# A change to a kernel

A Trainium2 kernel in raw Bass. Each change is traced through the code before it is run; then its result is given, and at the end why.

## The inputs

From the reference program:

~~~python
D_MODEL = 1024
BATCH = 1
SEQ = 512
DEPTH = 1
HGRN_EXPAND = 128
HGRN_WIDTH = D_MODEL
HGRN_HEADS = HGRN_WIDTH // HGRN_EXPAND
HGRN_HEAD_V = HGRN_WIDTH // HGRN_HEADS
HGRN_CHUNK = 16
POOL_WINDOWS = (2, 4, 8, 16)
POOL_GROUPS = len(POOL_WINDOWS)
POOL_WIDTH = D_MODEL
POOL_GROUP_DIM = POOL_WIDTH // POOL_GROUPS
D_FF = 4 * D_MODEL
IN_COLS = 4 * HGRN_WIDTH + POOL_WIDTH + 2 * D_MODEL
DEEPNORM_ALPHA = (2.0 * DEPTH) ** 0.25
DEEPNORM_BETA = (8.0 * DEPTH) ** -0.25
LN_EPS = 1e-5
RMS_EPS = 1e-6
DEPTH_2 = 2
HEAD_DIM = 64
FOX_HEADS = 8
RET_HEADS = 8
FOX_WIDTH = FOX_HEADS * HEAD_DIM
RET_WIDTH = RET_HEADS * HEAD_DIM
EVEN_MIX_WIDTH = FOX_WIDTH + RET_WIDTH
FOX_Q_BLOCK = 128
RET_CHUNK = 128
EVEN_SIZES = (FOX_WIDTH, FOX_WIDTH, FOX_WIDTH, FOX_HEADS, RET_WIDTH, RET_WIDTH, RET_WIDTH, EVEN_MIX_WIDTH)
EVEN_IN = sum(EVEN_SIZES)
EVEN_SPLITS = tuple(int(v) for v in np.cumsum(EVEN_SIZES)[:-1])
NSA_HEADS = 16
NSA_KV_GROUPS = 4
N_BRANCH = 3
CMP_BLOCK = 32
def setup_inputs(seed=0):
    out = dict(first_inputs(seed))
    for name, value in second_inputs(seed + 1).items():
        if name != "x":
            out[name + "_2"] = value
    return out
def setup_inputs(seed=0):
    import zlib
    import numpy as np
    out = dict(_drawn_inputs(seed))
    spreads = {}
    factors = {'lb_logits': 5.079,
     'hgrn_norm_g': 6.294,
     'pool_scale': 3.667,
     'even_b_f_2': 41.875,
     'even_gn_g_2': 2.906,
     'odd_norm_g_2': 3.447,
     'odd_b_gate_2': 7.003,
     'odd_pe_k_2': 8.0,
     'odd_pe_v_2': 3.591}
    for name, (base, spread) in spreads.items():
        noise = np.random.default_rng([zlib.crc32(name.encode()), seed]).standard_normal(out[name].shape)
        drawn = base * np.exp(spread * noise) if base else spread * noise
        out[name] = __import__('jax').numpy.asarray(drawn.astype(out[name].dtype))
    for name, factor in factors.items():
        out[name] = (out[name] * factor).astype(out[name].dtype)
    return out
~~~

## The kernel

This version passes the check below. Parts that the changes do not touch are left out, as marked.

~~~python
from contextlib import ExitStack
import numpy as np
import concourse.bass as bass
from concourse import mybir
F32 = mybir.dt.float32
U32 = mybir.dt.uint32
F16 = mybir.dt.float16
BF16 = mybir.dt.bfloat16
ALU = mybir.AluOpType
ACT = mybir.ActivationFunctionType
AX_X = mybir.AxisListType.X
RMAX = bass.bass_isa.ReduceOp.max
P = 128
SEQ = 512
DM = 1024
TT = SEQ // P
KC = DM // P
SLOTW = 256
NSLOT = 3
NHIGH = 3
# ... lines 21 to 26 left out
HD = 64
# ... lines 28 to 71 left out
    tok = (np.arange(TT)[None, :] * P + p[:, None])[:, :, None]
# ... lines 73 to 84 left out
    up = np.exp(lg[:, None] * pos[None, :])
    dn = np.exp(-lg[:, None] * pos[None, :]) * HD ** -0.5
# ... lines 87 to 96 left out
def build(nc, a, out):
# ... lines 98 to 100 left out
    with ctx:
# ... lines 102 to 105 left out
        wring = sb("wring", [P, NSLOT, KC, SLOTW])
        whigh = sb("whigh", [P, NHIGH, KC, SLOTW], F16)
# ... lines 108 to 138 left out
        bank = ctx.enter_context(nc.psum_tensor("bank", [P, 8, SEQ], F32))
        ps = [bank[:, i, :] for i in range(8)]
        SA, SB = ps[0:4], ps[4:8]
        block = ctx.enter_context(nc.Block())
        stream = []
        PAIRED = {"o1", "dn3", "oe", "oo"}
        def cols(w, c0, n=SLOTW):
            return w[:, c0:c0 + n].rearrange("(k p) n -> p k n", p=P)
        def add(key, w, c0, n, tiles=2):
            for i, c in enumerate(range(0, n, SLOTW)):
                m = min(SLOTW, n - c)
                last = 15 if key in PAIRED and i == 2 else tiles * (i + 1)
                stream.append((key, cols(w, c0 + c, m), m, last))
        W = a["w_in"][0]
# ... lines 153 to 163 left out
        MLP = [("up", 0), ("up", 1), ("dn", 0), ("up", 2), ("dn", 1), ("up", 3), ("dn", 2), ("dn", 3)]
# ... lines 165 to 169 left out
        W = a["even_w_in_2"][0]
# ... lines 171 to 179 left out
        W = a["odd_w_in_2"][0]
        add("kc", W, 1024, 256)
        add("vc", W, 1280, 256)
        def first_layer(x, i):
            rows = a[f"odd_w{x}1_2"][0][1024 * i:1024 * i + 1024, :]
            stream.append((f"c{x}{i}", rows.rearrange("(k p) n -> p k n", p=P), SLOTW, 1))
        add("ks", W, 1536, 256)
        first_layer("k", 0)
        add("kw", W, 2048, 256)
        first_layer("k", 1)
        add("vs", W, 1792, 256, 4)
# ... lines 191 to 198 stand in the diff
                 "kr", "vr", "ze", "kc", "vc", "ks", "kw", "vs", "vw", "gl", "qo", "zo"}
        split_slots = [i for i, (key, *_) in enumerate(stream) if key in SPLIT]
        NSPLIT = len(split_slots)
        wexp = sb("wexp", [P, NSPLIT])
        wsc = sb("wsc", [P, NSPLIT])
        winv = sb("winv", [P, NSPLIT])
        INPUTS = ("tr0", "gated", "ln1", "rms_e", "rms_o")
# ... lines 206 to 211 left out
        invq = sb("invq", [P, 12])
# ... lines 213 to 219 left out
        def first_slot(key):
            return slot_at(key, 0)
        def slot_at(key, slot):
            return [i for i, (k, *_) in enumerate(stream) if k == key][slot]
        def split_index(key, slot=0):
            return split_slots.index(slot_at(key, slot))
        def undo(key, slot):
            n = split_index(key, slot)
            return winv[:, n:n + 1]
        QSLOTS = {key: at for key, at in (("q", 0), ("qf", 4), ("qo", 6))}
# ... lines 230 to 235 left out
        consts_in = sem("consts_in")
        NCONST = 0
        w_in = [sem(f"w_in{j}") for j in range(NSLOT)]
# ... lines 239 to 243 left out
        mlp = [(f"{x}{b}", {"up": 8, "dn": 16}[x]) for x, b in MLP]
        counted = {}
        for s, kind, stages in (
# ... lines 247 to 253 stand in the diff
                               ("vw", 4), ("qo", 8)]),
            (dve_read, "_ev", [("tr0", 8), ("wp", 8), ("q", 8), ("wa", 8), ("o1", 16),
                               *[x for x in mlp if x[0][0] == "d"], ("qr", 4),
                               ("kr", 4), ("ze", 8), ("oe", 16), ("gl", 1), ("zo", 8), ("oo", 16)]),
        ):
            n = 0
            for stage, results in stages:
                counted[stage + kind] = (s, n)
                n += results
        def s_(name):
            if name in counted:
                return counted[name][0]
            if name not in S:
                S[name] = sem(name)
            return S[name]
        def n_(name, n):
            return n + (counted[name][1] if name in counted else 0)
        def counter():
            counts = {}
            def own(s):
                counts[s] = counts.get(s, 0) + 1
                return counts[s]
            return own
        const_loads = [
# ... lines 278 to 303 left out
        xhalves = halves(xT[:, :, :])
# ... lines 305 to 318 left out
        a2 = [slab[2][:, 0:4, :], slab[2][:, 4:8, :]]
        kdup = [slab[3][:, 0:4, :], slab[3][:, 4:8, :]]
# ... lines 321 to 365 left out
        SCORE_SLOTS, PROB_SLOTS, TURNED_SLOTS = 2, 4, 4
# ... lines 367 to 371 left out
        def probs(i, e, w):
            slot = 2 * (i % PROB_SLOTS) + e
# ... lines 374 to 382 left out
        def _(sp):
            for t in range(TT):
                sp.dma_start(res[:, t, :], a["x"][0, t * P:(t + 1) * P, :]).then_inc(x_in[t], 16)
                if t == 0:
                    sp.dma_start(ident[:, :], cd["ident"]).then_inc(ident_in, 16)
            for i, (_, src, n, _) in enumerate(stream):
                if i >= NSLOT:
# ... lines 390 to 395 stand in the diff
                dst, src = gain[name]
                pool.dma_start(dst, src.to_broadcast([P, DM]).rearrange("p (a n) -> p a n", a=2)).then_inc(s_(name + "_gain"), 16)
# ... lines 398 to 447 left out
        def _(pe):
            at = [0]
            def slot(key):
# ... lines 451 to 466 left out
            def feat(name, nm, src, banks, first=0, late=None, nlate=1, before=None):
                if late:
                    (xh, xl), w = src, [slot(name), slot(name)]
                    for chunks in (range(KC - nlate), range(KC - nlate, KC)):
                        for n in range(4):
                            if chunks[0] > 0 and n == 0:
                                pe.wait_ge(*late)
                            (wh, wl), ww, bank = w[n // 2], slice(n % 2 * P, n % 2 * P + P), banks[n][:, :]
                            for k in chunks:
                                pe.matmul(bank, wh[:, k, ww], xh[:, k, :], start=k == 0, stop=False)
                                pe.matmul(bank, wh[:, k, ww], xl[:, k, :], start=False, stop=False)
                                mm = pe.matmul(bank, wl[:, k, ww], xh[:, k, :], start=False, stop=k == KC - 1)
                            if chunks[0] > 0:
                                mm.then_inc(s_(name + "_mm"), 1)
                    first = 4
# ... lines 482 to 491 stand in the diff
                for k in range(KC):
                    if name in SPLIT:
                        (wh, wl), (xh, xl) = w, src
                        width = bank.shape[-1]
                        pe.matmul(bank, xh[:, k, tt], wh[:, k, 0:width], start=k == 0, stop=False)
                        pe.matmul(bank, xh[:, k, tt], wl[:, k, 0:width], start=False, stop=False)
# ... lines 498 to 500 left out
                mm.then_inc(s_(name + "_mm"), 1)
            def tok(name, nslots, src, banks, width=SLOTW, late=None, nlate=1, between=None):
                if late:
                    w = slot(name)
                    for chunks in (range(KC - nlate), range(KC - nlate, KC)):
                        for t in range(TT):
                            if between and chunks[0] == 0 and t == 1:
                                between()
                            if chunks[0] > 0 and t == 0:
                                pe.wait_ge(*late)
                            for k in chunks:
                                mm = pe.matmul(banks[t][:, 0:width], src[:, k, t * P:(t + 1) * P], w[:, k, :],
                                               start=k == 0, stop=k == KC - 1)
                            if chunks[0] > 0:
                                mm.then_inc(s_(name + "_mm"), 1)
                for s in range(1 if late else 0, nslots):
                    w = slot(name)
                    for t in range(TT):
                        n = s * TT + t
                        if n >= 4:
                            pe.wait_ge(s_(name + "_ev"), n_(name + "_ev", n - 3))
                        if between and not late and n == 2:
                            between()
                        tok_tile(name, w, t, src, banks[n % 4][:, 0:width])
# ... lines 525 to 566 left out
            def hgrn_scores(h):
                b = h % 2
                K = [side[:, 9 * b + i, :] for i in range(5)]
# ... lines 570 to 699 left out
            def turn_hidden(x):
                pe.wait_ge(s_("hid_tok"), x + 1)
                for m in range(2):
                    mm = pe.transpose(hidden_turned(x)[:, m * NG * NC:(m + 1) * NG * NC], htok[x][:, m * P:(m + 1) * P],
                                      ident[0:NG * NC, 0:NG * NC])
                mm.then_inc(s_("cmp_t"), 1)
            def second_layer(x):
                if x == 0:
                    pe.wait_ge(s_("nsa_in"), NSA_IN)
                pe.wait_ge(s_("hid_there"), x + 1)
                if x == 0:
                    for o in range(2):
                        for m in range(2):
                            mm = pe.matmul(SA[2][o * HD:o * HD + HD, 0:NG * NC], w2[0][:, m, :], hid[0][:, m, :],
                                           start=m == 0, stop=m == 1)
                else:
                    for g in range(NG):
                        for m in range(2):
                            mm = pe.matmul(SA[3][0:NC, g * HD:(g + 1) * HD], hid[1][:, m, g * NC:(g + 1) * NC], w2[1][:, m, :],
                                           start=m == 0, stop=m == 1)
                mm.then_inc(s_("cmp_mm"), 1)
# ... lines 721 to 746 left out
                turn_tile("tr0", res, ps, t)
# ... lines 748 to 796 left out
            for i, (kind, b) in enumerate(MLP):
                banks = (SA, SB)[i % 2]
                if i >= 2:
                    before, bb = MLP[i - 2]
# ... lines 801 to 814 left out
            feat_tile("fl", w, 0, xhalves, SA[0][0:8, :], width=8)
# ... lines 816 to 831 left out
            pe.wait_ge(s_("yr"), 2)
# ... lines 833 to 855 stand in the diff
            pe.wait_ge(s_("qo_ev"), n_("qo_ev", 8))
            pe.wait_ge(s_("zo_ev"), n_("zo_ev", 8))
# ... lines 858 to 864 stand in the diff
            assert at[0] == len(stream)
        @block.scalar
        def _(act):
            own = counter()
            def ev(name, n, dst, func=ACT.Copy, bank=None, **kw):
                act.wait_ge(s_(name + "_mm"), n_(name + "_mm", n + 1))
                act.activation(dst, bank, func, **kw).then_inc(s_(name + "_ev"), 1)
                act.wait_ge(s_(name + "_ev"), own(s_(name + "_ev")))
            def root(name, kind, t):
# ... lines 874 to 876 left out
                act.activation(stat[:, t, c:c + 1], stat[:, t, c:c + 1], ACT.Sqrt, bias=eps[:, e:e + 1],
                               scale=sc).then_inc(s_(name + "_r"), 1)
            def squares(name, t, x):
                act.wait_ge(s_(x), t + 1)
                act.activation(scr[:, 0:2, :].rearrange("p a n -> p (a n)"), res[:, t, :], ACT.Square,
# ... lines 882 to 887 stand in the diff
                    if key and t == 2:
                        high(slot_at(key, 0))
# ... lines 890 to 893 left out
                        root(rms, "rms", t)
# ... lines 895 to 900 stand in the diff
                        turned(rms or ln, banks, t)
            def turned(name, banks, t):
                c = INPUTS.index(name)
                act.wait_ge(s_("x_scale"), c + 1)
                for h in range(2):
                    n = 2 * t + h
                    act.wait_ge(s_(name + "_mm"), n_(name + "_mm", n + 1))
                    act.activation(xhalves[0][:, 4 * h:4 * h + 4, t * P:(t + 1) * P],
                                   banks[n % len(banks)][:, :].rearrange("p (j n) -> p j n", j=4), ACT.Copy,
                                   scale=xsc[:, c:c + 1]).then_inc(s_("x_high"), 1)
            split_before = set()
            def high(i):
                if i < len(stream) and stream[i][0] in SPLIT and i not in split_before:
                    split_before.add(i)
                    n, m = split_slots.index(i), stream[i][2]
                    if n >= NHIGH:
                        key, _, _, results = stream[split_slots[n - NHIGH]]
                        act.wait_ge(s_(key + "_mm"), n_(key + "_mm", results))
                    act.wait_ge(s_("w_scale"), n + 1)
                    act.activation(whigh[:, n % NHIGH, :, 0:m], wring[:, i % NSLOT, :, 0:m], ACT.Copy,
# ... lines 921 to 926 stand in the diff
                e, sc = (0, 1.0) if kind == "ln" else (1, 1.0 / DM)
                act.activation(v, v, ACT.Ln, bias=eps[:, e:e + 1], scale=sc).then_inc(act_chain, 1)
# ... lines 929 to 939 stand in the diff
                    period("pool", m // 2)
# ... lines 941 to 946 stand in the diff
                act.wait_ge(s_("lb_e"), own(s_("lb_e")))
            for m in range(8):
# ... lines 949 to 959 stand in the diff
                act.wait_ge(s_("q_mm"), n_("q_mm", m + 1))
                if m >= 2:
# ... lines 962 to 972 stand in the diff
                if h < HEADS_H:
                    if h >= 1:
                        act.wait_ge(s_("hg_k1"), h)
                    act.activation(scr[:, 0, :], kT[:, h, :], ACT.Ln, bias=lbt[:, 3, h:h + 1],
                                   scale=lbt[:, 4, h:h + 1]).then_inc(s_("hg_lf"), 1)
                if h >= 2:
# ... lines 979 to 981 left out
                    act.activation(scr[:, 5, :], SB[1][:, :], ACT.Ln, bias=eps[:, 1:2], scale=1.0 / P).then_inc(s_("hg_ln"), 1)
                if h < HEADS_H:
                    act.wait_ge(s_("hg_G"), h + 1)
                    act.activation(scr[:, 2, :], scr[:, 1, :], ACT.Exp).then_inc(s_("hg_e"), 1)
                    act.activation(scr[:, 0, :], scr[:, 1, :], ACT.Exp, scale=-1.0).then_inc(s_("hg_e"), 1)
# ... lines 987 to 989 left out
            def hgrn_copies(h):
# ... lines 991 to 1002 left out
                act.activation(prob[:, p0 + 2, 3 * P:4 * P], bank[:, 3 * P:4 * P], ACT.Copy).then_inc(s_("hg_eva"), 1)
                act.wait_ge(s_("hg_eva"), own(s_("hg_eva")))
                act.wait_ge(s_("hg_lvl"), r + 3)
                act.activation(prob[:, p0 + 1, 2 * P:4 * P], SA[(r + 2) % 4][:, 0:2 * P], ACT.Copy).then_inc(s_("hg_eva"), 1)
# ... lines 1007 to 1013 left out
            first_og = first_slot("og")
# ... lines 1015 to 1020 stand in the diff
                    ev("og", h, gateT[:, h, :], ACT.Sigmoid, bank=SB[2][:, :], scale=undo("og", h // 2))
                if h <= HEADS_H:
                    high(first_og + h + 1)
                if h >= 2:
                    act.wait_ge(s_("gate_x"), h - 1)
# ... lines 1026 to 1034 stand in the diff
            def hidden_high(b, q):
                act.wait_ge(s_("hid_scale"), b + 1)
                if b >= 2:
                    act.wait_ge(s_(f"dn{b - 2}_mm"), n_(f"dn{b - 2}_mm", 16))
                x, (high_half, _) = hidden(b)
                rows = slice(2 * q, 2 * q + 2)
                act.activation(high_half[:, rows, :], x[:, rows, :], ACT.Copy, scale=xsc[:, HIDDEN + b:HIDDEN + b + 1]).then_inc(s_("hid_high"), 1)
            for i, (kind, b) in enumerate(MLP):
                split_behind = {1: 0, 2: 1, 4: 2, 6: 3}.get(i)
                if kind == "up":
                    for m in range(8):
                        if m % 2 == 0:
                            period(f"up{b}", m // 2)
                        if m >= 2:
                            act.wait_ge(s_(f"hid{b}"), m - 1)
# ... lines 1050 to 1055 stand in the diff
                    for m in range(4):
                        period(f"dn{b}", m)
# ... lines 1058 to 1080 stand in the diff
            act.wait_ge(s_("fl_ev"), own(s_("fl_ev")))
            act.wait_ge(s_("fl_ev"), n_("fl_ev", 1))
            act.activation(frow[1], frow[0], ACT.Abs).then_inc(act_chain, 1)
            act.wait_ge(act_chain, own(act_chain))
            act.activation(frow[1], frow[1], ACT.Exp, scale=-1.0).then_inc(act_chain, 1)
            act.wait_ge(act_chain, own(act_chain))
            act.activation(frow[1], frow[1], ACT.Ln, bias=eps[0:8, 3:4]).then_inc(s_("fl_ln"), 1)
# ... lines 1088 to 1100 stand in the diff
                if m % 2 == 0:
                    period("ze", m // 2)
                act.wait_ge(s_("ze_mm"), n_("ze_mm", m + 1))
                if m >= 2:
# ... lines 1105 to 1110 stand in the diff
                    if i >= TURN_LAG:
# ... lines 1112 to 1115 left out
                        for e in range(2):
                            act.wait_ge(s_(n + f"_tp{e}"), s + 1)
                            act.activation(turned_probs(s, e)[:, 0:w], TPB[e][:, 0:w], ACT.Copy).then_inc(s_(n + f"_te{e}"), 1)
                    if i < N:
                        w = (steps[i][2] + 1) * P
                        act.wait_ge(s_(n + "_dm"), i + 1)
                        for e in range(2):
                            if i >= PROB_SLOTS:
                                act.wait_ge(s_(n + f"_tp{e}"), i - PROB_SLOTS + 1)
                            act.activation(probs(i, e, w), scores(i, e)[:, 0:w], ACT.Exp, scale=-1.0, bias=pair_stat(tmin, i, e),
                                           accum_out=pair_stat(tsum, i, e)).then_inc(s_(n + "_ex"), 1)
# ... lines 1127 to 1145 left out
            for h in range(8):
                for j in range(TT):
# ... lines 1148 to 1150 left out
                    act.activation(pT(h)[:, j, j * P:], SA[j][:, j * P:], ACT.Copy).then_inc(s_("rt_ea"), 1)
# ... lines 1152 to 1155 left out
                    pair_stats((h - 3) // 2)
# ... lines 1157 to 1183 stand in the diff
                act.activation(hsig[x], hidden_of(x), ACT.Sigmoid).then_inc(s_("hid_sg"), 1)
                act.wait_ge(s_("hid_sg"), own(s_("hid_sg")))
            def hidden_copy(x):
# ... lines 1187 to 1225 stand in the diff
            for m in range(8):
                if m % 2 == 0:
                    period("zo", m // 2)
                act.wait_ge(s_("zo_mm"), n_("zo_mm", m + 1))
                if m >= 2:
# ... lines 1231 to 1236 stand in the diff
                    act.activation(csc[g % 2], csc[g % 2], ACT.Exp, scale=-1.0).then_inc(s_("cs_e"), 1)
                    act.wait_ge(s_("cs_e"), own(s_("cs_e")))
                if g >= 1:
                    for hg in range(4):
                        n = 4 * (g - 1) + hg
                        act.wait_ge(s_("ct_mm"), n + 1)
                        act.activation(pcmp(n), SB[n % 4][0:NC, :], ACT.Copy).then_inc(s_("ct_ev"), 1)
# ... lines 1244 to 1247 left out
        def _(dve):
# ... lines 1249 to 1280 left out
            measured, split_before = set(), set()
            def measure(i):
                if i < len(stream) and stream[i][0] in SPLIT and i not in measured:
                    measured.add(i)
# ... lines 1285 to 1298 stand in the diff
                    dve.wait_ge(s_("w_scale"), own(s_("w_scale")))
            def low(i):
                if i < len(stream) and stream[i][0] in SPLIT and i not in split_before:
                    split_before.add(i)
                    n, m = split_slots.index(i), stream[i][2]
                    dve.wait_ge(s_("w_high"), n + 1)
                    dve.scalar_tensor_tensor(low_of(i)[:, :, 0:m], wring[:, i % NSLOT, :, 0:m], wsc[:, n:n + 1],
                                             whigh[:, n % NHIGH, :, 0:m], ALU.mult, ALU.subtract).then_inc(s_("w_low"), 1)
            def before(key, slot=0):
                low(slot_at(key, slot) + 1)
            def after(key, slot=0):
                measure(slot_at(key, slot) + 2)
            def turned_low(name, banks, t):
                i = INPUTS.index(name)
                for h in range(2):
                    n = 2 * t + h
                    dve.wait_ge(s_("x_high"), 8 * (i - (i > 0)) + n + 1)
                    dve.scalar_tensor_tensor(xhalves[1][:, 4 * h:4 * h + 4, t * P:(t + 1) * P],
                                             banks[n % len(banks)][:, :].rearrange("p (j n) -> p j n", j=4), xsc[:, i:i + 1],
                                             xhalves[0][:, 4 * h:4 * h + 4, t * P:(t + 1) * P], ALU.mult,
                                             ALU.subtract).then_inc(s_(name + "_ev"), 1)
            def folded(x):
                return x.rearrange("p (a n) -> p a n", a=2)
            def layer_norm(name, t):
                x = folded(res[:, t, :])
                for i in range(2):
                    ins = dve.bn_stats(stat[:, t, 6 * i:6 * i + 6], res[:, t, i * 512:(i + 1) * 512])
# ... lines 1326 to 1344 left out
            def add(name, n, s, t, banks, alpha):
                dve.wait_ge(s_(name + "_mm"), n_(name + "_mm", n + 1))
                r = res[:, t, s * SLOTW:(s + 1) * SLOTW]
                if name in SPLIT:
                    ins = dve.scalar_tensor_tensor(r, banks[n % 4][:, 0:SLOTW], undo(name, s), r, ALU.mult, ALU.add)
                else:
                    ins = dve.scalar_tensor_tensor(r, r, alpha, banks[n % 4][:, 0:SLOTW], ALU.mult, ALU.add)
                ins.then_inc(s_(name + "_ev"), 1)
# ... lines 1353 to 1378 left out
            def add_and_norm(name, banks, alpha, ln, rms, dst, nbanks, key):
# ... lines 1380 to 1414 left out
                if nbanks:
                    following = slot_at("vc", 0) if key == "kc" else slot_at(key, 1)
# ... lines 1417 to 1421 left out
            for t in range(TT):
                dve.wait_ge(x_in[t], 16)
                dve.tensor_reduce(xmax[:, t:t + 1], res[:, t, :], AX_X, ALU.max, apply_absolute_value=True).then_inc(dve_chain, 1)
                dve.wait_ge(dve_chain, own(dve_chain))
# ... lines 1426 to 1434 stand in the diff
            dve.wait_ge(consts_in, NCONST)
            dve.tensor_reduce(xmax[:, 1:2], ng[:, :], AX_X, ALU.max, apply_absolute_value=True).then_inc(s_("x_max"), 1)
# ... lines 1437 to 1447 left out
            for m in range(8):
# ... lines 1449 to 1454 left out
                for j in range(g + 1):
                    d = 1 << j
                    dst = wpad[j % 2]
# ... lines 1458 to 1512 left out
            def hgrn_levels(h):
                b = h % 2
                K = [side[:, 9 * b + i, :] for i in range(5)]
# ... lines 1516 to 1609 left out
                dve.scalar_tensor_tensor(kT[:, m, :], ps[m][:, :], undo("wa", m // 2), kT[:, m, :], ALU.mult, ALU.mult).then_inc(dve_chain, 1)
# ... lines 1611 to 1681 left out
            def attention(A):
                n, steps, N = A.name, A.steps, len(A.steps)
                per = TT * A.branches
                for i in range(N + VALUE_LAG + 1):
# ... lines 1686 to 1690 left out
                    if 1 <= i < N + 1:
# ... lines 1692 to 1696 left out
                        for e in range(2):
# ... lines 1698 to 1700 left out
                            else:
                                ins = dve.tensor_scalar(pr, pr, pair_stat(trec, s, e), gates[:, t, 3 * h + 1 + b:3 * h + 2 + b],
# ... lines 1703 to 1732 left out
            add_and_norm("oe", SA, 1.0, None, "rms_o", normed, SB, "kc")
            def add_positions(x, name):
# ... lines 1735 to 1740 stand in the diff
                    spread = bass.AP(tensor=pe_of.tensor, offset=pe_of.offset, ap=[list(pe_of.ap[0]), [1, 16], [0, 2], [0, NC]])
                    made = blocks[x].rearrange("p (c g n) -> p c g n", c=16, g=NG)[:, :, g, :]
                    dve.tensor_tensor(made, taken, spread, ALU.add).then_inc(s_("blocks"), 1)
# ... lines 1744 to 1771 stand in the diff
            dve.wait_ge(s_("gate"), 1)
# ... lines 1773 to 1827 left out
~~~

## The check

Each version is built for the chip and then run in the instruction-level simulator with its race detector on. The run must end, and the outputs must be finite and agree with the reference within bounds. A version can fail by a data race, a semaphore race, a deadlock, NaN or inf, wrong values, a read of memory that it has not written, or a refusal by the build. The simulator fills memory that was never written with NaN and refuses most reads of bytes that still belong to an earlier tile.

## Change 1, to the kernel above

~~~diff
--- before.py
+++ after.py
@@ -191,8 +191,10 @@
         first_layer("v", 0)
         add("vw", W, 2304, 256, 4)
         first_layer("v", 1)
+        add("qo", W, 0, 256)
         add("gl", W, 2560, 48, 4)
-        add("qo", W, 0, 1024)
+        for i in (1, 2, 3):
+            stream.append(("qo", cols(W, SLOTW * i), SLOTW, 2 * i + 2))
         add("zo", W, 2608, 1024)
         add("oo", a["odd_w_out_2"][0], 0, 1024, 4)
         SPLIT = {"pool", "gb", "f", "q", "v", "og", "ga", "wa", "up0", "up1", "up2", "up3", "dn0", "dn1", "dn2", "dn3", "qf", "kf", "vf", "fl", "qr",
@@ -247,7 +249,7 @@
             (mm_done, "_mm", [("tr0", 8), ("pool", 8), ("gb", 8), ("f", 8), ("wp", 8), ("q", 8), ("v", 16), ("wa", 8), ("o1", 16), *mlp, ("qf", 4), ("kf", 4),
                               ("vf", 8), ("fl", 1), ("qr", 4), ("kr", 4), ("vr", 8), ("ze", 8), ("oe", 16),
                               ("kc", 2), ("vc", 2), ("ks", 2), ("ck0", 1), ("kw", 2), ("ck1", 1), ("vs", 4), ("cv0", 1),
-                              ("vw", 4), ("cv1", 1), ("gl", 4), ("qo", 8), ("zo", 8), ("oo", 16)]),
+                              ("vw", 4), ("cv1", 1), ("qo", 8), ("zo", 8), ("oo", 16)]),
             (act_read, "_ev", [("pool", 8), ("gb", 8), ("f", 8), ("v", 16),
                                *[x for x in mlp if x[0][0] == "u"], ("qf", 4), ("kf", 4), ("vf", 8), ("fl", 1),
                                ("vr", 8), ("kc", 2), ("vc", 2), ("ks", 2), ("kw", 2), ("vs", 4),
@@ -390,6 +392,9 @@
                     key, _, _, results = stream[i - NSLOT]
                     sp.wait_ge(s_(key + "_mm"), n_(key + "_mm", results))
                 sp.dma_start(wring[:, i % NSLOT, :, 0:n], src).then_inc(w_in[i % NSLOT], 16)
+                if i == NSLOT - 1:
+                    for dst, source in const_loads:
+                        sp.dma_start(dst, source, allow_slow_non_contiguous=True).then_inc(consts_in, 16)
         @block.gpsimd
         def _(pool):
             def load_gain(name):
@@ -482,10 +487,10 @@
                 for n in range(first, nm):
                     if n >= 4:
                         pe.wait_ge(s_(name + "_ev"), n_(name + "_ev", n - 3))
+                    if before and n in before:
+                        before[n]()
                     if n % 2 == 0:
                         w = slot(name)
-                    if before and n in before:
-                        before[n]()
                     feat_tile(name, w, n % 2 * P, src, banks[n % len(banks)][:, :])
             def tok_tile(name, w, t, src, bank):
                 tt = slice(t * P, (t + 1) * P)
@@ -833,23 +838,28 @@
             tok_and_norm("oe", slab[2], SA, "rms_o", normed, SB, 1, "kc", SA, (s_("yr"), 4), nlate=2, between=last_variances)
             feat("vc", 2, xhalves, SB)
             pe.wait_ge(s_("kc_ev"), n_("kc_ev", 2))
+            pe.wait_ge(s_("kc_half"), 2)
             feat("ks", 2, xhalves, SA)
             first_layer(0, 0)
             pe.wait_ge(s_("vc_ev"), n_("vc_ev", 2))
+            pe.wait_ge(s_("vc_half"), 2)
             feat("kw", 2, xhalves, SB)
             first_layer(0, 1)
             pe.wait_ge(s_("ks_ev"), n_("ks_ev", 2))
+            pe.wait_ge(s_("ks_half"), 2)
             tok("vs", 1, xhalves, VBANKS[0], between=lambda: turn_hidden(0))
             second_layer(0)
             first_layer(1, 0)
             pe.wait_ge(s_("kw_ev"), n_("kw_ev", 2))
+            pe.wait_ge(s_("kw_half"), 2)
             pe.wait_ge(s_("vs_ev"), n_("vs_ev", 4))
             tok("vw", 1, xhalves, VBANKS[1])
             first_layer(1, 1)
-            tok("gl", 1, xhalves, [SA[0][:, P * t:P * t + P] for t in range(TT)], width=48)
-            turn_hidden(1)
+            def behind_first_queries():
+                second_layer(1)
+                tok("gl", 1, xhalves, [SA[0][:, P * t:P * t + P] for t in range(TT)], width=48)
             pe.wait_ge(s_("vw_ev"), n_("vw_ev", 4))
-            feat("qo", 8, xhalves, SB, before={1: lambda: second_layer(1)})
+            feat("qo", 8, xhalves, SB, before={1: lambda: turn_hidden(1), 2: behind_first_queries})
             pe.wait_ge(s_("cmp_ev"), 2)
             pe.wait_ge(s_("gl_ev"), n_("gl_ev", 1))
             feat("zo", 8, xhalves, SA)
@@ -858,7 +868,9 @@
             compressed_attention()
             pe.wait_ge(s_("ct_ev"), 16)
             pe.wait_ge(s_("ks_ev"), n_("ks_ev", 2))
+            pe.wait_ge(s_("ks_half"), 2)
             pe.wait_ge(s_("kw_ev"), n_("kw_ev", 2))
+            pe.wait_ge(s_("kw_half"), 2)
             attention(NSA)
             pe.wait_ge(s_("nsa_y"), 7)
             tok_and_norm("oo", slab[1], SA, None, None, None, 0, None, None, (s_("nsa_y"), 8))
@@ -882,6 +894,8 @@
                                accum_out=stat[:, t, 17:18]).then_inc(s_(name + "_v"), 1)
             def norms(ln, rms, banks, key, x=None):
                 lag = 2 if ln and rms else 1
+                if key:
+                    size_of(slot_at(key, 0))
                 for t in range(TT):
                     if ln and t >= lag:
                         turned(rms or ln, banks, t - lag)
@@ -895,6 +909,7 @@
                     if not ln and banks and t >= lag:
                         turned(rms, banks, t - lag)
                 if banks:
+                    size_of(slot_at(key, 1) if key != "kc" else slot_at("vc", 0))
                     for t in range(TT - lag, TT):
                         if t == TT - 1:
                             high(slot_at(key, 1) if key != "kc" else slot_at("vc", 0))
@@ -921,6 +936,19 @@
                                    scale=wsc[:, n:n + 1]).then_inc(s_("w_high"), 1)
             def period(key, slot=0):
                 high(slot_at(key, slot) + 1)
+            summed = set()
+            def size_of(i):
+                if i < len(stream) and stream[i][0] in SPLIT and i not in summed:
+                    summed.add(i)
+                    n, m = split_slots.index(i), stream[i][2]
+                    if n >= NHIGH:
+                        key, _, _, results = stream[split_slots[n - NHIGH]]
+                        act.wait_ge(s_(key + "_mm"), n_(key + "_mm", results))
+                    act.wait_ge(w_in[i % NSLOT], 16 * (i // NSLOT + 1))
+                    act.activation(whigh[:, n % NHIGH, :, 0:m].bitcast(BF16), wring[:, i % NSLOT, :, 0:m], ACT.Abs,
+                                   accum_out=wsc[:, n:n + 1]).then_inc(s_("w_max"), 1)
+            def following(key, slot=0):
+                size_of(slot_at(key, slot) + 2)
             def rstd(name, kind, t):
                 act.wait_ge(s_(name + "_v"), n_(name + "_v", t + 1))
                 v = stat[:, t, 16:17]
@@ -929,11 +957,11 @@
                 act.wait_ge(act_chain, own(act_chain))
                 act.activation(v, v, ACT.Exp, scale=-0.5).then_inc(s_(name + "_r"), 1)
                 act.wait_ge(s_(name + "_r"), own(s_(name + "_r")))
-            for dst, src in const_loads:
-                act.dma_start(dst, src, allow_slow_non_contiguous=True).then_inc(consts_in, 16)
+            size_of(0)
             for t in range(TT):
                 turned("tr0", ps, t)
             high(0)
+            size_of(1)
             act.wait_ge(s_("pads"), 1)
             for m in range(8):
                 if m % 2 == 0:
@@ -941,6 +969,8 @@
                 if m >= 2:
                     act.wait_ge(s_("pooled"), m - 1)
                 ev("pool", m, vpad[m % 2][:, CH:], bank=SA[m % 4][:, :], scale=undo("pool", m // 2))
+                if m % 2 == 0:
+                    following("pool", m // 2)
             act.wait_ge(s_("lb_d"), 1)
             for i in (1, 2):
                 act.activation(lbt[:, i, :], lbt[:, i, :], ACT.Exp).then_inc(s_("lb_e"), 1)
@@ -949,11 +979,16 @@
                 if m % 2 == 0:
                     period("gb", m // 2)
                 ev("gb", m, mixT[:, m, :], ACT.Sigmoid, bank=SB[m % 4][:, :], scale=undo("gb", m // 2))
+                if m % 2 == 0:
+                    following("gb", m // 2)
             for m in range(8):
                 if m % 2 == 0:
                     period("f", m // 2)
                 ev("f", m, kT[:, m, :], ACT.Sigmoid, bank=SA[m % 4][:, :], scale=undo("f", m // 2))
+                if m % 2 == 0:
+                    following("f", m // 2)
             period("wp")
+            following("wp")
             for m in range(8):
                 if m % 2 == 0:
                     period("q", m // 2)
@@ -962,11 +997,15 @@
                     act.wait_ge(s_("q_ev"), n_("q_ev", m - 1))
                 act.activation(scr[:, m % 2, :], SA[m % 4][:, :], ACT.Sigmoid, scale=undo("q", m // 2)).then_inc(s_("q_sg"), 1)
                 act.wait_ge(s_("q_sg"), own(s_("q_sg")))
+                if m % 2 == 0:
+                    following("q", m // 2)
             for n in range(16):
                 s, t = divmod(n, TT)
                 if t == 0:
                     period("v", s)
                 ev("v", n, vtok[:, t, s * SLOTW:(s + 1) * SLOTW], bank=SB[n % 4][:, 0:SLOTW], scale=undo("v", s))
+                if t == 1:
+                    following("v", s)
             act.wait_ge(s_("q_ev"), n_("q_ev", 8))
             act.wait_ge(s_("lb"), 1)
             def hgrn_gates(h):
@@ -1015,6 +1054,7 @@
             for h in range(HEADS_H + 2):
                 hgrn_gates(h)
                 if 1 <= h <= HEADS_H:
+                    size_of(first_og + h + 1)
                     hgrn_copies(h - 1)
                     ev("ga", h - 1, kT[:, h - 1, :], ACT.Sigmoid, bank=SB[3][:, :], scale=undo("ga", (h - 1) // 2))
                 if h < HEADS_H:
@@ -1026,9 +1066,11 @@
                     act.activation(ghalves[0][:, h - 2, :], qT[:, h - 2, :], ACT.Copy, scale=xsc[:, 1:2]).then_inc(s_("gate_high"), 1)
                 if 1 <= h <= HEADS_H:
                     hgrn_square(h - 1)
+            size_of(slot_at("wa", 2))
             high(slot_at("wa", 2))
             for i in range(4):
                 period("wa", i)
+                following("wa", i)
             norms("ln1", None, SB, "up0")
             for t in range(TT):
                 act.activation(res[:, t, :], res[:, t, :], ACT.Copy, scale=ALPHA).then_inc(s_("res_scaled"), 1)
@@ -1050,6 +1092,8 @@
                         elif b > 0:
                             act.wait_ge(s_(f"hid{b - 1}"), 7 + m)
                         ev(f"up{b}", m, scr[:, m % 2, :], ACT.Relu, bank=(SA, SB)[i % 2][m % 4][:, :], scale=undo(f"up{b}", m // 2))
+                        if m % 2 == 0:
+                            following(f"up{b}", m // 2)
                         if m < 4 and split_behind is not None:
                             hidden_high(split_behind, m)
                 elif b < 3:
@@ -1058,23 +1102,33 @@
                         if m in (1, 2) and split_behind is not None:
                             hidden_high(split_behind, 2 * m - 2)
                             hidden_high(split_behind, 2 * m - 1)
+                        following(f"dn{b}", m)
             for i in range(3):
                 period("dn3", i)
+                if i < 2:
+                    following("dn3", i)
             norms("ln2", "rms_e", SA, "qf")
             for m in range(4):
                 if m % 2 == 0:
                     period("qf", m // 2)
                 ev("qf", m, slab[0][:, m, :], bank=SB[m][:, :], scale=undo_q("qf", m // 2))
+                if m % 2 == 0:
+                    following("qf", m // 2)
             for m in range(4):
                 if m % 2 == 0:
                     period("kf", m // 2)
                 ev("kf", m, slab[0][:, 4 + m, :], bank=SA[m][:, :], scale=undo("kf", m // 2))
+                if m % 2 == 0:
+                    following("kf", m // 2)
             for n in range(8):
                 s, t = divmod(n, TT)
                 if t == 0:
                     period("vf", s)
                 ev("vf", n, vtok[:, t, s * SLOTW:(s + 1) * SLOTW], bank=SB[n % 4][:, 0:SLOTW], scale=undo("vf", s))
+                if t == 1:
+                    following("vf", s)
             period("fl")
+            following("fl")
             act.wait_ge(s_("fl_mm"), n_("fl_mm", 1))
             ins = act.activation(frow[0], SA[0][0:8, :], ACT.Identity, bias=bf_[:, 0:1], scale=undo("fl", 0)[0:8, :])
             ins.then_inc(s_("fl_ev"), 1)
@@ -1088,13 +1142,17 @@
             act.wait_ge(s_("fl_ln"), own(s_("fl_ln")))
             for i in range(2):
                 period("qr", i)
+                following("qr", i)
             for i in range(2):
                 period("kr", i)
+                following("kr", i)
             for n in range(8):
                 s, t = divmod(n, TT)
                 if t == 0:
                     period("vr", s)
                 ev("vr", n, vtok[:, t, 512 + s * SLOTW:512 + (s + 1) * SLOTW], bank=SB[n % 4][:, 0:SLOTW], scale=undo("vr", s))
+                if t == 1:
+                    following("vr", s)
             act.wait_ge(s_("frow"), 1)
             act.activation(side[HD:HD + 8, 15, :], side[0:8, 15, :], ACT.Copy).then_inc(s_("frow_both"), 1)
             for m in range(8):
@@ -1105,6 +1163,8 @@
                     act.wait_ge(s_("ze_ev"), n_("ze_ev", m - 1))
                 act.activation(scr[:, m % 2, :], SA[m % 4][:, :], ACT.Sigmoid, scale=undo("ze", m // 2)).then_inc(s_("ze_sg"), 1)
                 act.wait_ge(s_("ze_sg"), own(s_("ze_sg")))
+                if m % 2 == 0:
+                    following("ze", m // 2)
             def attention(A):
                 n, steps, N = A.name, A.steps, len(A.steps)
                 for i in range(N + TURN_LAG):
@@ -1157,27 +1217,18 @@
             pair(3)
             pair_stats(3)
             norms(None, "rms_o", SB, "kc", x="oe_x")
-            def block_rows(x, name):
-                period(name)
-                for m in range(2):
-                    act.wait_ge(s_(name + "_mm"), n_(name + "_mm", m + 1))
-                    bank = (SA, SB)[x][m]
-                    for o in range(2):
-                        r = slice(o * HD, o * HD + HD)
-                        act.activation(a2[x][0:HD, 2 * m + o, :], bank[r, :], ACT.Copy, scale=undo(name, 0)[r, :])
-                        ins = act.activation(a2[x][HD:P, 2 * m + o, 0:SEQ - 1], bank[r, 1:SEQ], ACT.Copy, scale=undo(name, 0)[r, :])
-                    ins.then_inc(s_(name + "_ev"), 1)
-                    act.wait_ge(s_(name + "_ev"), own(s_(name + "_ev")))
-            def keys_twice(x, name):
-                period(name)
-                for m in range(2):
-                    act.wait_ge(s_(name + "_mm"), n_(name + "_mm", m + 1))
-                    for o in range(2):
-                        r = slice(o * HD, o * HD + HD)
-                        act.activation(kdup[x][0:HD, 2 * m + o, :], (SA, SB)[x][m][r, :], ACT.Copy, scale=undo(name, 0)[r, :])
-                        ins = act.activation(kdup[x][HD:P, 2 * m + o, :], (SA, SB)[x][m][r, :], ACT.Copy, scale=undo(name, 0)[r, :])
-                    ins.then_inc(s_(name + "_ev"), 1)
-                    act.wait_ge(s_(name + "_ev"), own(s_(name + "_ev")))
+            def block_rows(x, name, m):
+                act.wait_ge(s_(name + "_mm"), n_(name + "_mm", m + 1))
+                rows = (SA, SB)[x][m][0:HD, :]
+                act.activation(a2[x][0:HD, 2 * m, :], rows, ACT.Copy, scale=undo(name, 0)[0:HD, :])
+                act.activation(a2[x][HD:P, 2 * m, 0:SEQ - 1], rows[:, 1:SEQ], ACT.Copy, scale=undo(name, 0)[0:HD, :]).then_inc(s_(name + "_ev"), 1)
+                act.wait_ge(s_(name + "_ev"), own(s_(name + "_ev")))
+            def keys_twice(x, name, m):
+                act.wait_ge(s_(name + "_mm"), n_(name + "_mm", m + 1))
+                rows = (SA, SB)[x][m][0:HD, :]
+                act.activation(kdup[x][0:HD, 2 * m, :], rows, ACT.Copy, scale=undo(name, 0)[0:HD, :])
+                act.activation(kdup[x][HD:P, 2 * m, :], rows, ACT.Copy, scale=undo(name, 0)[0:HD, :]).then_inc(s_(name + "_ev"), 1)
+                act.wait_ge(s_(name + "_ev"), own(s_(name + "_ev")))
             def hidden_sigmoid(x):
                 last = "c" + "kv"[x] + "1_mm"
                 act.wait_ge(s_(last), n_(last, 1))
@@ -1187,39 +1238,56 @@
                 act.wait_ge(s_("cmp_t"), x + 1)
                 act.activation(hid[x].rearrange("p m n -> p (m n)"), hidden_turned(x), ACT.Copy).then_inc(s_("hid_there"), 1)
                 act.wait_ge(s_("hid_there"), own(s_("hid_there")))
-            block_rows(0, "kc")
-            block_rows(1, "vc")
-            keys_twice(0, "ks")
+            period("kc")
+            following("kc")
+            for m in range(2):
+                block_rows(0, "kc", m)
+            period("vc")
+            for m in range(2):
+                block_rows(1, "vc", m)
+            following("ks")
+            keys_twice(0, "ks", 0)
             period("ck0")
-            keys_twice(1, "kw")
+            keys_twice(0, "ks", 1)
+            following("kw")
+            keys_twice(1, "kw", 0)
             period("ck1")
+            keys_twice(1, "kw", 1)
             hidden_sigmoid(0)
-            period("vs")
             for t in range(TT):
+                if t == 3:
+                    period("cv0")
                 ev("vs", t, vtok[:, t, 0:256], bank=VBANKS[0][t][:, 0:256], scale=undo("vs", 0))
                 if t == 1:
                     hidden_copy(0)
+                    following("vs")
             act.wait_ge(s_("cmp_mm"), 1)
             act.activation(kcmp, SA[2][:, 0:NG * NC], ACT.Copy).then_inc(s_("cmp_ev"), 1)
             act.wait_ge(s_("cmp_ev"), own(s_("cmp_ev")))
-            period("cv0")
-            period("vw")
             for t in range(TT):
+                if t == 3:
+                    period("cv1")
                 ev("vw", t, vtok[:, t, 256:512], bank=VBANKS[1][t][:, 0:256], scale=undo("vw", 0))
-            period("cv1")
+                if t == 1:
+                    following("vw")
             hidden_sigmoid(1)
-            period("gl")
-            hidden_copy(1)
+            following("cv1")
             for m in range(8):
                 if m % 2 == 0:
                     period("qo", m // 2)
                 ev("qo", m, slab[0][:, m, :], bank=SB[m % 4][:, :], scale=undo_q("qo", m // 2))
+                if m == 0:
+                    hidden_copy(1)
+                if m % 2 == 0:
+                    following("qo", m // 2)
                 if m == 1:
+                    period("gl")
                     act.wait_ge(s_("cmp_mm"), 2)
                     for half in vcmp:
                         ins = act.activation(half, SA[3][0:NC, 0:256], ACT.Copy)
                     ins.then_inc(s_("cmp_ev"), 1)
                     act.wait_ge(s_("cmp_ev"), own(s_("cmp_ev")))
+                    following("gl")
             act.wait_ge(s_("gl_ev"), n_("gl_ev", 1))
             act.activation(gates[:, :, :], gates[:, :, :], ACT.Sigmoid).then_inc(s_("gate"), 1)
             act.wait_ge(s_("gate"), own(s_("gate")))
@@ -1231,6 +1299,8 @@
                     act.wait_ge(s_("zo_ev"), n_("zo_ev", m - 1))
                 act.activation(scr[:, m % 2, :], SA[m % 4][:, :], ACT.Sigmoid, scale=undo("zo", m // 2)).then_inc(s_("zo_sg"), 1)
                 act.wait_ge(s_("zo_sg"), own(s_("zo_sg")))
+                if m % 2 == 0:
+                    following("zo", m // 2)
             for g in range(NG + 1):
                 if g < NG:
                     act.wait_ge(s_("cs_d"), g + 1)
@@ -1285,14 +1355,11 @@
                     key, _, m, _ = stream[i]
                     n = split_slots.index(i)
                     c = slice(n, n + 1)
-                    dve.wait_ge(w_in[i % NSLOT], 16 * (i // NSLOT + 1))
-                    dve.tensor_reduce(wsc[:, c], wring[:, i % NSLOT, :, 0:m], mybir.AxisListType.XY, ALU.max,
-                                      apply_absolute_value=True).then_inc(s_("w_max"), 1)
                     dve.wait_ge(s_("w_all"), n + 1)
                     x = input_of(i)
                     last = scale_of(wexp[:, c], wsc[:, c], winv[:, c], xinv[:, x:x + 1])
                     if key in QSLOTS:
-                        q = QSLOTS[key] + i - first_slot(key)
+                        q = QSLOTS[key] + sum(k == key for k, *_ in stream[:i])
                         last = dve.tensor_scalar(invq[:, q:q + 1], winv[:, c], float(P) ** -0.5 if key == "q" else -HD ** -0.5,
                                                  None, ALU.mult)
                     last.then_inc(s_("w_scale"), 1)
@@ -1426,9 +1493,8 @@
             dve.tensor_reduce(xmax[:, 0:1], xmax[:, 0:4], AX_X, ALU.max).then_inc(s_("x_max"), 1)
             dve.wait_ge(s_("x_all"), 1)
             input_scale("tr0")
-            turned_low("tr0", ps, 0)
             measure(0)
-            for t in range(1, TT):
+            for t in range(TT):
                 turned_low("tr0", ps, t)
             low(0)
             measure(1)
@@ -1735,6 +1801,7 @@
                 for m in range(2):
                     g = slice(2 * m, 2 * m + 2)
                     dve.wait_ge(s_(name + "_ev"), n_(name + "_ev", m + 1))
+                    dve.wait_ge(s_(name + "_half"), m + 1)
                     rows = a2[x][:, g, :]
                     taken = bass.AP(tensor=rows.tensor, offset=rows.offset, ap=[list(rows.ap[0]), [2, 16], [SEQ, 2], [16, NC]])
                     pe_of = petab[x]
@@ -1744,28 +1811,44 @@
             def hidden_silu(x):
                 dve.wait_ge(s_("hid_sg"), x + 1)
                 dve.tensor_tensor(htok[x], hidden_of(x), hsig[x], ALU.mult).then_inc(s_("hid_tok"), 1)
+            def second_half(x, name, dst, m, shift):
+                dve.wait_ge(s_(name + "_mm"), n_(name + "_mm", m + 1))
+                rows = (SA, SB)[x][m][HD:P, :]
+                dve.tensor_scalar(dst[0:HD, 2 * m + 1, :], rows, undo(name, 0)[HD:P, :], None, ALU.mult)
+                dve.tensor_scalar(dst[HD:P, 2 * m + 1, 0:SEQ - shift], rows[:, shift:SEQ], undo(name, 0)[HD:P, :], None, ALU.mult)                    .then_inc(s_(name + "_half"), 1)
+            after("kc")
+            for m in range(2):
+                second_half(0, "kc", a2[0], m, 1)
             dve.wait_ge(s_("nsa_in"), NSA_IN)
-            before("kc")
             add_positions(0, "kc")
-            after("kc")
             before("vc")
+            for m in range(2):
+                second_half(1, "vc", a2[1], m, 1)
             add_positions(1, "vc")
-            after("vc")
-            for key in ("ks", "ck0", "kw", "ck1"):
-                before(key)
-                after(key)
+            after("ks")
+            second_half(0, "ks", kdup[0], 0, 0)
+            before("ck0")
+            second_half(0, "ks", kdup[0], 1, 0)
+            after("kw")
+            second_half(1, "kw", kdup[1], 0, 0)
+            before("ck1")
+            second_half(1, "kw", kdup[1], 1, 0)
             hidden_silu(0)
-            for key in ("vs", "cv0", "vw", "cv1"):
-                before(key)
-                after(key)
+            after("vs")
+            before("cv0")
+            after("vw")
+            before("cv1")
+            after("cv1")
             hidden_silu(1)
+            before("qo", 0)
+            after("qo", 0)
             before("gl")
             dve.wait_ge(s_("gl_mm"), n_("gl_mm", 4))
             dve.scalar_tensor_tensor(gates[:, :, :], SA[0].rearrange("p (t n) -> p t n", t=TT)[:, :, 0:48], undo("gl", 0),
                                      bgate[:, :].unsqueeze(1).to_broadcast([P, TT, 48]), ALU.mult, ALU.add).then_inc(s_("gl_ev"), 1)
             dve.wait_ge(s_("gl_ev"), own(s_("gl_ev")))
             after("gl")
-            for i in range(4):
+            for i in range(1, 4):
                 before("qo", i)
                 after("qo", i)
             silu("zo", slab[5])
~~~

### Trace

1. Hunks in diff order.
 - Stream tail: `qo` slot 0 precedes `gl`, then `qo` 1..3 with results 4, 6, 8.
 - `("gl", 4)` leaves `mm_done`, so `gl_mm` is a private semaphore.
 - SP issues `const_loads` after load 2; ACT's loop is removed.
 - In `feat`, `before[n]()` precedes `slot(name)`.
 - PE gains `_half` waits; `turn_hidden(1)` and `gl` move inside `qo`, where `second_layer(1)` goes from n=1 to n=2.
 - ACT gains `size_of`/`following`: Abs into `whigh`, sum into `wsc`, increment of `w_max`. Calls are added in most phases.
 - `block_rows` and `keys_twice` keep the lower 64 rows; DVE's `second_half` takes rows 64..127 of SA/SB[0..1] into `a2`/`kdup`.
 - DVE's `measure` loses its reduction; the invq index and the startup and tail orders change.

2. Does the stream match PE consumption? The tail is kc, vc, ks, ck0, kw, ck1, vs, cv0, vw, cv1, qo0, gl, qo1, qo2, qo3, zo. In `feat`, n=0 takes qo0; n=1 turns hidden; n=2 first runs `behind_first_queries`, whose `tok` takes gl, and then `slot` takes qo1. n=4 takes qo2 and n=6 qo3. The swap of `before` and `slot` is what makes this match.

3. Are counts right? qo starts directly after cv1 in `mm_done`; gl increments only `gl_mm`, to 4. The gl stream entry has last=4 and DVE waits for 4. qo0 has last=2. No gl increment can satisfy a qo wait. Closed.

4. Does the invq index survive? For qo1, `i - first_slot` would give 2. The new sum counts earlier qo entries and gives 1, so q = 7; qo3 gives 9. The tile has 12 columns. Closed.

5. Is `whigh` free when Abs writes it? `size_of` waits for the `_mm` results of split entry n-3, the last PE user of that third. The BF16 bitcast keeps two bytes per element and the range of fp32, so the junk does not overflow. `high(n)` overwrites it on the same engine, after `w_scale`, which depends on `w_max`. `wsc` is fp32. Abs, accumulator output and SBUF operands are legal on ScalarE.

6. Does a sum instead of a maximum spoil the scale? It is an upper bound on each partition's maximum, so fp16 cannot overflow. Over at most 2048 elements it can exceed the maximum by some hundreds for ordinary weights, costing about 8 or 9 binades. The high/low split keeps most bits. `scale_of`'s target is left out, so a small precision question remains. `winv` is formed from the same value.

7. Is the tail order of size, high, measure and low consistent? ACT sizes: ks (`following("kc")`), kw, vs, vw, qo0, gl (`following("cv1")`), qo1, qo2, qo3, zo0. DVE measures: `after("kc")`=ks, `after("ks")`=kw, vs, vw, qo0, gl, `after("qo",0)`=qo1, `after("gl")`=qo2, then qo3. Same order. Highs: ks, kw, vs, vw, qo0, gl, qo1, qo2. Lows follow the same sequence. `before("kc")`, which named low(vc), is removed. ACT's `norms` sizes and highs vc itself, and DVE's matching `following` lines in `add_and_norm` are left out; the removal rests on them.

8. Can the ks/kw part cycle? ACT sizes ks before `block_rows`; the load needs an oe result. DVE then takes kc halves, adds positions after `kc_ev`, and lows ks, whose high ACT issues at `period("vc")`. PE's wait on `kc_half` 2 comes after vc is issued and DVE reaches it without ks's products. size(kw) needs vc's products. size(vs) needs ck0, whose blocks DVE has already made. size(vw) needs ck1 and follows `hidden_copy(0)`; the `hidden_silu(0)` it needs precedes `after("vs")`. No cycle.

9. The qo/gl knot: ACT highs gl at m=0, evacuates qo 0, then waits in `hidden_copy(1)` for PE's transpose at n=1. That needs `hid_tok` 2, issued by DVE before `before("qo",0)`. ACT sizes qo1, needing cv1's load release only. After qo 1 it highs qo1, then waits `cmp_mm` 2; PE's second layer at n=2 has `hid_there` 2. gl needs low(gl), already given. DVE's low(qo1) precedes its wait for `gl_mm`. size(qo2) needs qo0 products, 2, done. Everything advances.

10. Earlier phases. `following` after the first tile of slot s sizes s+2, whose load needs slot s-1, complete by then. In hgrn, h=8 sizes first_og+9 and waits for first_og+6; with alternating og/ga that is og3, whose head 7 was evacuated at h=7. In dn0, m=3 sizes up2's slot 1 after dn0's slot 2; hidden(1)'s highs were given at m=1,2, so ACT owes PE nothing there. dn3 sizes slots 2 and 3 in its loop, qf at `norms`. At startup `measure(0)` precedes `turned_low`, but ACT's `size_of(0)` precedes `turned`. DVE's hgrn placements are left out.

11. Do ACT and DVE collide in a bank? ACT reads partitions 0..63 and DVE 64..127 of the same bank. The Trainium skill's PSUM page sets collisions per bank and 32-partition quadrant; these quadrants are disjoint. DVE has one PSUM tensor input plus an SBUF pointer scalar, both starting at partition 64: legal.

12. Are reuse and readers of the halves ordered? SA[0..1] are rewritten by ks after `kc_ev` and `kc_half`; vs waits ks's pair, kw waits vc's, vw waits kw's. `add_positions` waits `_half` m+1 before reading `a2`. NSA attention waits `ks_half` and `kw_half`. The increment sits on the second DVE instruction of a FIFO engine, covering the first. Writes to 2m+1 do not meet ACT's 2m.

13. Does qo overwrite hidden state? qo 0 now enters SB[0] before `hid_tok` 2, and qo 1 enters SB[1] before `hid_there` 2. The banks of `hidden_of(1)` and `hidden_turned(1)` are left out; SB[2] and SB[3] are safe because n=2 waits `hid_there`. vw's banks are covered by `vw_ev` 4. gl's SA[0] follows `vs_ev` 4 and the ks reads. Nothing printed places hidden data in SB[0] or SB[1].

14. Constants on SP use the same semaphore and increment of 16 each, after three loads that wait for nothing. No SP wait precedes them.

15. No certain fault appears. The riskiest new access is DVE's read of the upper half of the key banks, closed by `pe.wait_ge(s_("kc_half"), 2)` and its three siblings. Residual risk lies in the omitted hidden banks and DVE order. A pass is forecast.

Verdict before the run: it passes the check (chance of passing: 77 in 100).

### Result

The version passed the check. It also gave the right result on a Trainium2 chip.

## Why change 1 passed

A near version read memory that it had not written, or went out of bounds:

~~~text
RuntimeError: Attempt to read data for sbuf tensor invq (id: 51) accessed memory that's uninitialized
~~~

From that version to this one:

~~~diff
--- before.py
+++ after.py
@@ -1360,5 +1360,5 @@
                     last = scale_of(wexp[:, c], wsc[:, c], winv[:, c], xinv[:, x:x + 1])
                     if key in QSLOTS:
-                        q = QSLOTS[key] + i - first_slot(key)
+                        q = QSLOTS[key] + sum(k == key for k, *_ in stream[:i])
                         last = dve.tensor_scalar(invq[:, q:q + 1], winv[:, c], float(P) ** -0.5 if key == "q" else -HD ** -0.5,
                                                  None, ALU.mult)
~~~

The easiest break is the column of `invq` once `gl` sits between `qo` slots 0 and 1.

The first hunk makes the stream qo0, gl, qo1, qo2, qo3. `QSLOTS` gives `qo` the base 6. The near version computed `QSLOTS[key] + i - first_slot(key)`, so the four slots wrote columns 6, 8, 9 and 10, and nothing wrote column 7. ACT scales each query tile with `undo_q("qo", m // 2)`, where `m // 2` runs 0 to 3. `undo_q` is left out, but it likely reads base plus slot: 6, 7, 8, 9. Tile m = 2 would then read column 7.

The near version's message reports just such a read: `invq` "accessed memory that's uninitialized". It names neither the column nor the reader.

The passing line counts only earlier entries of the same key, `sum(k == key for k, *_ in stream[:i])`, so `gl` is skipped and columns 6, 7, 8, 9 are written. Before the change the `qo` entries were contiguous, which made the distance from the first slot equal to the slot number; that contiguity was the protection.

The deciding index comes from the code. That unwritten memory is refused is the check's stated rule, confirmed by the message. The chip result is given for the passing version only; the near version on a chip is not run.

The trace in hindsight. Step 4 decided it: it found the old index 2 for qo1, the new index 1, and column 7. It did not follow the read through the omitted `undo_q`.

Step 9 is false in "needing cv1's load release only": `size_of` for qo1 also waits for the four `vw_mm` results, since vw is three split entries earlier. PE issues vw before cv1, so no cycle follows.

Step 10 is false in "after the first tile of slot s": for v, vf and vr the call stands at `t == 1`, after the second tile, and for wp, wa, dn, fl, qr and kr no ACT evacuation stands before it.

Steps 6, 7, 10 and 13 leaned on omitted lines (scale target, `add_and_norm`, hgrn order, hidden banks). The pass settles these for the checked run.

To carry over. When an entry of another key is put inside a run of stream entries, recompute every index formed as a distance from the first entry of that key, and compare the columns written with the columns the reader's slot number selects.
